# A change to a kernel

A Trainium2 kernel in raw Bass. Each change is traced through the code before it is run; then its result is given, and at the end why.

## The inputs

From the reference program:

~~~python
D_MODEL = 1024
BATCH = 1
SEQ = 1024
DEPTH = 2
A_HEADS = 4
A_QK_DIM = 64
A_V_DIM = 2 * A_QK_DIM
A_QK_COLS = A_HEADS * 2 * A_QK_DIM
A_WIDTH = A_HEADS * A_V_DIM
ROPE_THETA = 500000.0
ROPE_DIM = A_QK_DIM // 4
Q_BLOCK = 128
NEG_INF = -1e30
C_WIDTH = 512
CONV_WIDTH = 3
R_HEADS = 4
R_QK_DIM = 64
R_V_DIM = 2 * R_QK_DIM
R_QK_COLS = R_HEADS * R_QK_DIM
R_WIDTH = R_HEADS * R_V_DIM
R_CHUNK = 128
RET_THETA = 10000.0
N_BRANCH = 3
BRANCH_WIDTH = 512
EPS = 1e-6
SPLIT_SIZES = (A_QK_COLS, A_QK_COLS, A_WIDTH, A_WIDTH,
               C_WIDTH, C_WIDTH, C_WIDTH, C_WIDTH,
               R_QK_COLS, R_QK_COLS, R_WIDTH, R_WIDTH,
               N_BRANCH * D_MODEL)
IN_COLS = sum(SPLIT_SIZES)
D_MIX = D_MODEL
CONV_WIDTH_2 = D_MIX // 4
CONV_GROUPS = 4
CONV_K = 31
MLA_HEADS = 8
MLA_NOPE = 64
MLA_ROPE = 32
MLA_QK = MLA_NOPE + MLA_ROPE
MLA_V = 64
MLA_WIDTH = MLA_HEADS * MLA_V
Q_LORA = 768
KV_LORA = 256
ROPE_THETA_2 = 10000.0
SG_HEADS = 4
SG_CHUNK = 128
def setup_inputs(seed=0):
    out = dict(first_inputs(seed))
    for name, value in second_inputs(seed + 1).items():
        if name != "x":
            out[name + "_2"] = value
    return out
def setup_inputs(seed=0):
    import zlib
    import numpy as np
    out = dict(_drawn_inputs(seed))
    spreads = {}
    factors = {'attn_subln_g': 8.0,
     'final_norm_g': 3.452,
     'conv_b_2': 4.823,
     'conv_ln_g_2': 35.232,
     'conv_ln_b_2': 64.0,
     'conv_pw_b_2': 45.36,
     'q_norm_g_2': 4.593,
     'qk_q_g_2': 5.279,
     'qk_k_g_2': 4.459,
     'sg_ln_g_2': 64.0,
     'sg_ln_b_2': 200.0,
     'sg_b_2': 6.468,
     'branch_norm_g_2': 5.282}
    for name, (base, spread) in spreads.items():
        noise = np.random.default_rng([zlib.crc32(name.encode()), seed]).standard_normal(out[name].shape)
        drawn = base * np.exp(spread * noise) if base else spread * noise
        out[name] = __import__('jax').numpy.asarray(drawn.astype(out[name].dtype))
    for name, factor in factors.items():
        out[name] = (out[name] * factor).astype(out[name].dtype)
    return out
~~~

## The kernel

This version passes the check below. Parts that the changes do not touch are left out, as marked.

~~~python
from contextlib import ExitStack
import numpy as np
import concourse.bass as bass
from concourse import mybir
F32 = mybir.dt.float32
F32R = mybir.dt.float32r
BF16 = mybir.dt.bfloat16
ALU = mybir.AluOpType
ACT = mybir.ActivationFunctionType
AX_X = mybir.AxisListType.X
class Group:
    pass
P = 128
SEQ, D_MODEL, DEPTH = 1024, 1024, 2
KT = D_MODEL // P
NT = SEQ // P
HALF = SEQ // 2
EPS = 1e-6
NEG = -1e30
HEADS = 4
# ... lines 21 to 28 left out
B1_PRELUDE = [("q", 0, 0), ("q", 0, 1), ("sq", 0, 0), ("k", 0, 0), ("sq", 0, 1), ("k", 0, 1), ("sk", 0, 0),
              ("sk", 0, 1), ("v", 0, 0), ("v", 0, 1)]
B1_SLOTS = [([("vt", 0, 0)], [("q", 1, 0)]),
# ... lines 32 to 67 left out
def pieces(slots, heads, h, q, after):
    return [(p[0], h + p[1], p[2]) for p in slots[q][after]
            if 0 <= h + p[1] < heads and (len(p) == 3 or p[3] == (h == heads - 1))]
def all_pieces(prelude, slots, heads):
    out = list(prelude)
    for h in range(heads):
        for q in range(NT):
            out += pieces(slots, heads, h, q, 0) + pieces(slots, heads, h, q, 1)
    return out
def panels_of_block1():
    out = []
    for kind, h, half in all_pieces(B1_PRELUDE, B1_SLOTS, HEADS):
        if kind in ("q", "k", "v", "z") and half == 0:
# ... lines 81 to 85 left out
    for pr in range(HEADS // 2):
# ... lines 87 to 111 left out
    for kind, p, sd, half in all_pair_pieces():
        if kind in ("q", "kv"):
# ... lines 114 to 116 left out
def runs(panels):
    out, off = [], 0
    for p in range(0, len(panels), 2):
# ... lines 120 to 122 left out
        else:
            out.append([p, 1, sizes, off])
        off += sum(sizes)
    return out, off
def uses_of_block1():
    a = [("s", h, q, c) for h in range(HEADS) for q in range(NT) for c in (0, 1)]
# ... lines 129 to 145 left out
    a += [("cq", 0), ("cq", 1), ("cq", 2), ("cq", 3), ("pw", 0), ("pw", 1), ("zm", 0), ("zm", 1), ("sg", 0), ("sg", 1)]
    a += [("cq", 4), ("cq", 5), ("ckv", 0), ("ckv", 1), ("zm", 2), ("zm", 3)]
    t = ["cmean", "smean", "cvar", "svar", "cbn", ("vst", 0), ("vst", 1), "wgt", "sbn", "cqs", "kr", "ckvs",
         "krswap", "mbn"]
    a += [("s", p, i) for p in range(PAIRS) for i in range(STEPS)]
    return a, t
def uses_of_pairs():
# ... lines 153 to 169 stand in the diff
    def buf(self, use):
        return self.at[use] % self.buffers
    def filled(self, L, use, j=0):
# ... lines 173 to 186 stand in the diff
    def upto(self, L, k):
        return self.sem, L * self.per + k + self.before
class Chain:
    def __init__(self, sem, per_layer, base=0):
        self.sem, self.per, self.k, self.L, self.base = sem, per_layer, 0, 0, base
    def step(self, eng, ins):
        ins.then_inc(self.sem, 1)
        self.k += 1
        eng.wait_ge(self.sem, self.L * self.per + self.k + self.base)
    def layer(self, L):
        self.k, self.L = 0, L
# ... lines 198 to 237 left out
def build(nc, per1, per2, x, w1, par1, lamv, finalg, w2, par2, pww, sgw, sgb, consts, ropes, out, xs):
    counts = {}
    with ExitStack() as top:
        def sem(name):
            return top.enter_context(nc.semaphore(name))
        def sb(name, shape, dt=F32):
            return top.enter_context(nc.sbuf_tensor(name, shape, dt))
        X = sb("X", [P, KT, SEQ])
# ... lines 246 to 257 left out
        psA = top.enter_context(nc.psum_tensor("psA", [P, 2, SEQ], F32))
        psT = top.enter_context(nc.psum_tensor("psT", [P, 2, SEQ], F32))
# ... lines 260 to 264 left out
        env.maskb, env.rope, env.epsc, env.psA, env.psT = maskb, rope, epsc, psA, psT
# ... lines 266 to 270 left out
def three_pass_half(pe, dst, whi, wlo, rhi, rlo, nk, M, half, begun, arrived=None):
# ... lines 272 to 283 left out
def three_pass(pe, ps, whi, wlo, rhi, rlo, nk, M, begun, first=True, last=True, arrived=None,
# ... lines 285 to 287 left out
    for k in order:
        if arrived is not None:
            arrived(k)
        cols = slice(k * M, (k + 1) * M)
        for w, r, end in ((whi, rhi, False), (whi, rlo, False), (wlo, rhi, True)):
            for h in (0, 1):
                mm = pe.matmul(dst[h], w[:, cols], r[k][:, h * HALF:(h + 1) * HALF],
# ... lines 295 to 332 left out
def first_block(env, per, counts):
    nc, X, Hhi, Hlo, rope, ident, ones = env.nc, env.X, env.Hhi, env.Hlo, env.rope, env.ident, env.ones
    psA, psT, identb, maskb, epsc = env.psA, env.psT, env.identb, env.maskb, env.epsc
    SCALE = A_QK ** -0.5
    with ExitStack() as ctx:
        def sem(name):
            return ctx.enter_context(nc.semaphore("b1_" + name))
        def sb(name, shape, dt=F32):
            return ctx.enter_context(nc.sbuf_tensor("b1_" + name, shape, dt))
# ... lines 342 to 354 left out
        swapr = sb("swapr", [P, P])
        rtab = sb("rtab", [P, K.n - K.dmask])
        rowmax = sb("rowmax", [P, 2])
        negmax = sb("negmax", [P, 2, 2])
        rowsum = sb("rowsum", [P, 2, 2])
        inv = sb("inv", [P, 2, 2])
        credit = sb("credit", [P, 2])
# ... lines 362 to 372 stand in the diff
        s.w_loaded = [sem("w_loaded0"), sem("w_loaded1")]
        consts_in, params_in, mask_in = sem("consts_in"), sem("params_in"), sem("mask_in")
        x_in = [sem("x_in0"), sem("x_in1")]
        x_turned, setup = sem("x_turned"), sem("setup")
        rope_in = Tally(sem("rope_in"), 2 * 16)
        x_ready = Tally(sem("x_ready"), KT)
        out_filled = Tally(sem("out_filled"), KT)
# ... lines 380 to 385 left out
        rotated = Tally(sem("rotated"), 4 * HEADS)
        nmax = Tally(sem("nmax"), HEADS * NT)
        mixed = Tally(sem("mixed"), HEADS * NT)
        a_sq, a_rs, a_out = (Tally(sem(n), 2 * HEADS) for n in ("a_sq", "a_rs", "a_out"))
        b_hi, b_lo = (Tally(sem(n), 2 * HEADS + 2 * B1_TILES) for n in ("b_hi", "b_lo"))
        merged = Tally(sem("merged"), 2 * KT)
        c_out = Tally(sem("c_out"), B1_TILES)
        rk_scaled, r_rot = Tally(sem("rk_scaled"), HEADS // 2), Tally(sem("r_rot"), HEADS)
        r_sq, r_rs, r_out = (Tally(sem(n), HEADS) for n in ("r_sq", "r_rs", "r_out"))
        m_hi, m_lo = Tally(sem("m_hi"), KT), Tally(sem("m_lo"), KT)
        f_sum, f_rs = sem("f_sum"), sem("f_rs")
        dve_step = Chain(sem("dve_step"), per.get("d1", 1), 2)
# ... lines 398 to 400 left out
        WT = X[:, 0:4].rearrange("p a b -> p (a b)").rearrange("p (k q) -> p k q", k=NT)
        PR = [[X[:, 4], X[:, 5]], [X[:, 6], X[:, 7]]]
        TMP, ROT = upad[:, 2:2 + HALF], upad[:, 2 + HALF:]
        SQSUM = wk[:, 7]
        Q, KK, V, R_ROT = wk[:, 0], wk[:, 1], wk[:, 2], wk[:, 7]
        RSQ, R_RAWQ, R_RAWK, R_RAWV = upad[:, 2:], rraw[:, 0], wk[:, 5], rraw[:, 1]
        KZ, SM, KS, ST, QX = wk[:, 4], wk[:, 4], wk[:, 5], wk[:, 6], wk[:, 7]
        DM = rtab[:, 0:HEADS * P].rearrange("p (h c) -> p h c", h=HEADS)
# ... lines 409 to 419 left out
        def head_rows(h):
            return slice((h % 2) * A_QK, (h % 2 + 1) * A_QK)
        def ring_of(use):
            return (A, psA) if use in A.at else (T, psT)
        block = ctx.enter_context(nc.Block())
# ... lines 425 to 439 left out
        def _(pe):
            def panel(L, name, rhi, rlo, nk=KT, j=0, arrived=None):
# ... lines 442 to 446 left out
                else:
                    if A.before(name):
                        pe.wait_ge(*A.room(L, name, j))
                    dst, done = psA[:, A.buf(name)], A.filled_sem
                three_pass(pe, dst, env.Whi[:, p % 2], env.Wlo[:, p % 2], [rhi[:, k] for k in range(nk)],
                           [rlo[:, k] for k in range(nk)], nk, P, s.panel_begun, arrived=arrived).then_inc(done, 1)
            def full(dst, lhsT, rhs, start=True, stop=True):
                for h in (0, 1):
                    c = slice(h * HALF, (h + 1) * HALF)
                    mm = pe.matmul(dst[:, c], lhsT, rhs[:, c], start=start, stop=stop)
                return mm
            def turn(dst, src, blocks):
                for i in range(blocks):
                    mm = pe.transpose(dst[:, i * P:(i + 1) * P], src[:, i * P:(i + 1) * P], ident[:])
                return mm
            def swap(L, use, raw, mat, raw_tile):
                pe.wait_ge(*A.drained(L, raw))
                if T.before(use):
                    pe.wait_ge(*T.room(L, use))
                full(psT[:, T.buf(use)], mat[:], raw_tile).then_inc(T.filled_sem, 1)
            def scores(L, h, q):
                n = (q + 1) * P
                for c in (0, 1):
                    use = ("s", h, q, c)
                    if A.before(use):
                        pe.wait_ge(*A.room(L, use))
                if q == 0:
                    pe.wait_ge(*rotated.upto(L, 4 * h + 4))
                for k0 in range(0, n, HALF):
                    k1 = min(n, k0 + HALF)
                    for c in (0, 1):
                        dst, rows = psA[:, A.buf(("s", h, q, c))], slice(c * A_QK, (c + 1) * A_QK)
                        pe.matmul(dst[:, k0:k1], AQ[h % 2][rows, q * P:n], AK[h % 2][rows, k0:k1], start=True,
                                  stop=k1 < n)
                for c in (0, 1):
                    dst = psA[:, A.buf(("s", h, q, c))]
                    pe.matmul(dst[:, q * P:n], identb[:], maskb[:], start=False, stop=True)\
                        .then_inc(A.filled_sem, 1)
            def piece(L, use):
                def arrived(k):
# ... lines 487 to 493 stand in the diff
                if F.before(use):
                    pe.wait_ge(*F.room(L, use))
                if kind in ("q", "k", "v", "z"):
                    mm = three_pass_half(pe, psF, env.Whi[:, p % 2], env.Wlo[:, p % 2],
                                         [Hhi[:, k] for k in range(KT)], [Hlo[:, k] for k in range(KT)], KT, P,
                                         half, None if half else s.panel_begun, arrived if use == B1_PRELUDE[0] else None)
                elif kind in ("sq", "sk"):
                    mm = pe.matmul(psF, swapa[:], RAW[:, c], start=True, stop=True)
                elif kind == "vt":
                    mm = turn(psF, RAW[:, c], NT // 2)
                else:
                    pe.wait_ge(*a_sq.upto(L, 2 * h + half + 1))
# ... lines 506 to 513 stand in the diff
                    c0 = max(0, k - 4 * g) * P
                    mm = pe.matmul(psAV[:, c0:], AVAL[h % 2][:, k * P:(k + 1) * P], WT[:, k, c0:],
                                   start=k == 0, stop=k == 4 * g + 3)
                mm.then_inc(AV.filled_sem, 1)
            def attention(L):
                for use in B1_PRELUDE:
                    piece(L, use)
                scores(L, 0, 0)
                for h in range(HEADS):
                    for q in range(NT):
                        if q + 1 < NT:
                            scores(L, h, q + 1)
                        elif h + 1 < HEADS:
                            scores(L, h + 1, 0)
                        for use in pieces(B1_SLOTS, HEADS, h, q, 0):
                            piece(L, use)
                        if q == 4:
# ... lines 531 to 540 stand in the diff
                piece(L, ("ss", HEADS - 1, 1))
            def merge(L, i):
                with pe.Fori(0, KT) as j:
                    panel(L, ("gate", i, 0), Hhi, Hlo, j=j)
                    pe.wait_ge(*b_lo.upto(L, (8, 12)[i]))
                    pe.wait_ge(*b_hi.upto(L, (8, 12)[i]))
                    panel(L, ("branch", i, 0), Bhi, Blo, B1_TILES, j=j)
            def turn_keys(L, pr):
                use = ("ks", pr)
                pe.wait_ge(*rk_scaled.upto(L, pr + 1))
                pe.wait_ge(*T.room(L, use))
                turn(psT[:, T.buf(use)], KZ, NT).then_inc(T.filled_sem, 1)
            def turn_values(L, h):
                use = ("rvt", h)
                pe.wait_ge(*A.drained(L, ("rv", h)))
                pe.wait_ge(*T.room(L, use))
                turn(psT[:, T.buf(use)], R_RAWV, NT).then_inc(T.filled_sem, 1)
            def chunk_scores(L, h):
# ... lines 559 to 561 left out
                pe.wait_ge(*ring.room(L, use))
                for n in range(NT):
                    c = slice(n * P, (n + 1) * P)
                    mm = pe.matmul(ps[:, ring.buf(use), c], KK[rows, c], Q[rows, c], start=True, stop=True)
                mm.then_inc(ring.filled_sem, 1)
            def chunk_states(L, h):
# ... lines 568 to 571 left out
                pe.wait_ge(*T.room(L, use))
                for n in range(NT - 1):
                    mm = pe.matmul(psT[rows, T.buf(use), n * P:(n + 1) * P],
                                   KS[:, n * P + (h % 2) * A_QK:n * P + (h % 2 + 1) * A_QK],
                                   V[:, n * P:(n + 1) * P], start=True, stop=True)
                mm.then_inc(T.filled_sem, 1)
            def chunk_outputs(L, h):
                use, rows = ("ro", h), head_rows(h)
                ring, ps = ring_of(use)
                pe.wait_ge(*ring.room(L, use))
                pe.wait_ge(*ring_of(("rs", h))[0].drained(L, ("rs", h)))
                pe.wait_ge(*T.drained(L, ("kv", h)))
                for n in range(NT):
                    c = slice(n * P, (n + 1) * P)
# ... lines 586 to 588 left out
                mm.then_inc(ring.filled_sem, 1)
            def head_squares(L, h):
                use = ("rss", h)
                pe.wait_ge(*r_sq.upto(L, h + 1))
                pe.wait_ge(*T.room(L, use))
                full(psT[:, T.buf(use)], ones[:], RSQ).then_inc(T.filled_sem, 1)
            pe.wait_ge(consts_in, 64)
            for t in range(NT):
# ... lines 597 to 599 left out
                turn(psA[:, t % 2], wk[:, 2 + t % 2], KT).then_inc(x_turned, 1)
            pe.wait_ge(setup, 1)
            with pe.Fori(0, DEPTH) as L:
                pe.wait_ge(*sq_added.upto(L, KT))
                full(psT[:, 0], ones[:], SQSUM).then_inc(summed.sem, 1)
# ... lines 605 to 665 left out
            full(psT[:, 0], ones[:], SQSUM).then_inc(summed.sem, 1)
        @block.scalar
        def _(act):
            def root(L, use, dst, mean, done, cols=SEQ):
                act.wait_ge(*T.filled(L, use))
                act.activation(dst, psT[:, T.buf(use), 0:cols], ACT.Ln, bias=epsc[:, 0:1], scale=mean)\
                    .then_inc(T.freed(use), 1)
                act.wait_ge(*T.drained(L, use))
                act.activation(dst, dst, ACT.Exp, scale=-0.5).then_inc(done, 1)
            def take(L, use, dst, func=ACT.Copy, j=0):
                act.wait_ge(*A.filled(L, use, j))
                act.activation(dst, psA[:, A.buf(use)], func).then_inc(A.freed(use), 1)
            def exps(L, h, q):
                act.wait_ge(*nmax.upto(L, h * NT + q + 1))
                n = (q + 1) * P
                for c in (0, 1):
                    use = ("s", h, q, c)
                    act.activation(PR[q % 2][c][:, 0:n], psA[:, A.buf(use), 0:n], ACT.Exp,
                                   bias=negmax[:, q % 2, c:c + 1], scale=SCALE,
# ... lines 685 to 691 stand in the diff
                        act.wait_ge(*rotated.upto(L, 4 * h + half + (1 if kind == "k" else 3)))
                    act.activation(RAW[:, c], psF, ACT.Copy).then_inc(F.freed(use), 1)
                elif kind == "z":
                    act.wait_ge(*F.filled(L, use))
                    if h:
                        act.wait_ge(*a_out.upto(L, 2 * h - 1 + half))
                    act.activation(Z[:, c], psF, ACT.Silu).then_inc(F.freed(use), 1)
                    act.preload_act_table_set("natural_log_exp_and_others")
                elif kind == "ss":
                    n = 2 * h + half
                    act.wait_ge(*F.filled(L, use))
                    act.activation(TMP, psF, ACT.Ln, bias=epsc[:, 0:1], scale=1.0 / P).then_inc(F.freed(use), 1)
                    act.wait_ge(*F.drained(L, use))
                    act.activation(TMP, TMP, ACT.Exp, scale=-0.5).then_inc(a_rs.sem, 1)
            def split(L, h, half):
                c = slice(half * HALF, (half + 1) * HALF)
                act.wait_ge(*a_out.upto(L, 2 * h + half + 1))
                act.activation(Bhi[:, h, c], TMP, ACT.Copy).then_inc(b_hi.sem, 1)
            def values(L, h, g):
                act.wait_ge(*AV.filled(L, (h, g)))
                if (h, g) != (0, 0):
                    act.wait_ge(*b_lo.upto(L, 2 * h + g))
                act.activation(TMP, psAV, ACT.Square).then_inc(a_sq.sem, 1)
            def attention(L):
                act.preload_act_table_set("natural_log_exp_and_others")
                for use in B1_PRELUDE:
# ... lines 718 to 720 left out
                for h in range(HEADS):
                    for q in range(NT):
                        if q + 1 < NT:
                            exps(L, h, q + 1)
                        elif h + 1 < HEADS:
                            exps(L, h + 1, 0)
                        for use in late:
                            piece(L, use)
                        for use in pieces(B1_SLOTS, HEADS, h, q, 0):
                            piece(L, use)
                        if q == 4:
# ... lines 732 to 741 stand in the diff
                        for use in pieces(B1_SLOTS, HEADS, h, q, 1):
                            if use[0] == "ss":
                                late.append(use)
                            else:
                                piece(L, use)
                values(L, HEADS - 1, 1)
                piece(L, ("ss", HEADS - 1, 1))
                split(L, HEADS - 1, 1)
            def gates(L, i):
                with act.Fori(0, KT // 2) as jj:
                    for b in (0, 1):
                        use = ("gate", i, b)
                        act.wait_ge(*A.drained(L, ("branch", i, 0), jj * 2 + b - 2))
                        act.wait_ge(*A.filled(L, use, jj * 2))
                        act.activation(wk[:, b], psA[:, A.buf(use)], ACT.Sigmoid).then_inc(A.freed(use), 1)
            def keys(L, pr):
                act.wait_ge(*T.filled(L, ("ks", pr)))
                act.activation(KS, psT[:, T.buf(("ks", pr))], ACT.Copy).then_inc(T.freed(("ks", pr)), 1)
            def head_norm(L, h):
# ... lines 761 to 763 left out
                act.wait_ge(*ring.filled(L, use))
# ... lines 765 to 769 left out
                act.activation(Bhi[:, h], RSQ, ACT.Copy).then_inc(b_hi.sem, 1)
# ... lines 771 to 776 left out
            with act.Fori(0, DEPTH) as L:
# ... lines 778 to 783 left out
                act_step.step(act, act.activation(wk[:, 2], psT[:, 0], ACT.Ln, bias=epsc[:, 0:1],
                                                  scale=1.0 / D_MODEL))
                act.activation(wk[:, 2], wk[:, 2], ACT.Exp, scale=-0.5).then_inc(rstd.sem, 1)
                for j in range(KT):
                    act.wait_ge(*h_scaled.upto(L, j + 1))
                    act.activation(Hhi[:, j], X[:, j], ACT.Copy).then_inc(h_hi.sem, 1)
# ... lines 790 to 793 left out
                act.wait_ge(*rotated.upto(L, 4 * HEADS))
                act.dma_start(rope[:], env.ropes[1]).then_inc(rope_in.sem, 16)
                gates(L, 0)
                for c in range(B1_TILES):
# ... lines 798 to 805 left out
                    act.activation(Bhi[:, c], wk[:, 7], ACT.Copy).then_inc(b_hi.sem, 1)
# ... lines 807 to 829 left out
                for j in range(KT):
                    act.wait_ge(*merged.upto(L, KT + j + 1))
                    act.activation(Hhi[:, j], X[:, j], ACT.Copy).then_inc(m_hi.sem, 1)
# ... lines 833 to 841 left out
            act.activation(wk[:, 2], psT[:, 0], ACT.Ln, bias=epsc[:, 0:1], scale=1.0 / D_MODEL).then_inc(f_sum, 1)
# ... lines 843 to 845 left out
        def _(dve):
            def step(ins):
                dve_step.step(dve, ins)
            def rotate(L, use, raw, raw_tile, dst, done):
                dve.wait_ge(*A.drained(L, raw))
                step(dve.tensor_tensor(dst, raw_tile, rope[:, 0], ALU.mult))
                dve.wait_ge(*T.filled(L, use))
                dve.tensor_tensor(R_ROT, psT[:, T.buf(use)], rope[:, 1], ALU.mult).then_inc(T.freed(use), 1)
                dve.wait_ge(*T.drained(L, use))
                dve.tensor_tensor(dst, dst, R_ROT, ALU.add).then_inc(done, 1)
            def maxima(L, h, q):
                n = (q + 1) * P
                for c in (0, 1):
                    use = ("s", h, q, c)
                    dve.wait_ge(*A.filled(L, use))
                    step(dve.reduce_max(rowmax[:, c:c + 1], psA[:, A.buf(use), 0:n], AX_X))
                dve.tensor_scalar(negmax[:, q % 2], rowmax[:], -SCALE, None, ALU.mult).then_inc(nmax.sem, 1)
            def mix(L, h, q):
                n = (q + 1) * P
                p0, p1 = PR[q % 2][0][:, 0:n], PR[q % 2][1][:, 0:n]
                dve.wait_ge(*A.drained(L, ("s", h, q, 0)))
                dve.wait_ge(*A.drained(L, ("s", h, q, 1)))
                step(dve.reciprocal(inv[:, q % 2], rowsum[:, q % 2]))
                step(dve.tensor_scalar(p1, p1, inv[:, q % 2, 1:2], lam[:, 4:5], ALU.mult, ALU.mult))
                dve.scalar_tensor_tensor(out=p0, in0=p0, scalar=inv[:, q % 2, 0:1], in1=p1, op0=ALU.mult, op1=ALU.add)\
# ... lines 871 to 877 stand in the diff
                    dve.tensor_tensor(ROT, psF, rope[:, 1, c], ALU.mult).then_inc(F.freed(use), 1)
                    step(dve.tensor_tensor(dst, RAW[:, c], rope[:, 0, c], ALU.mult))
                    dve.wait_ge(*F.drained(L, use))
                    dve.tensor_tensor(dst, dst, ROT, ALU.add).then_inc(rotated.sem, 1)
                    dve.wait_ge(*rotated.upto(L, 4 * h + half + (1 if kind == "sq" else 3)))
                elif kind == "vt":
                    dve.wait_ge(*F.filled(L, use))
                    dve.tensor_copy(AVAL[h % 2][:, c], psF).then_inc(F.freed(use), 1)
                elif kind == "ss":
                    n = 2 * h + half
                    dve.wait_ge(*a_rs.upto(L, n + 1))
                    dve.scalar_tensor_tensor(out=TMP, in0=psAV, scalar=gcol[:, 0:1], in1=TMP, op0=ALU.mult,
                                             op1=ALU.mult).then_inc(AV.freed((h, half)), 1)
                    dve.wait_ge(*AV.drained(L, (h, half)))
                    dve.wait_ge(*F.drained(L, ("z", h, half)))
                    dve.tensor_tensor(TMP, TMP, Z[:, c], ALU.mult).then_inc(a_out.sem, 1)
            def split(L, h, half):
                c = slice(half * HALF, (half + 1) * HALF)
# ... lines 896 to 898 left out
            def attention(L):
                for use in B1_PRELUDE:
# ... lines 901 to 903 left out
                for h in range(HEADS):
                    for q in range(NT):
# ... lines 906 to 908 left out
                        elif h + 1 < HEADS:
# ... lines 910 to 913 left out
                        for after in (0, 1):
                            for use in pieces(B1_SLOTS, HEADS, h, q, after):
                                if use[0] == "ss":
                                    late.append(use)
# ... lines 918 to 921 left out
                piece(L, ("ss", HEADS - 1, 1))
                split(L, HEADS - 1, 1)
            def merge(L, i):
                with dve.Fori(0, KT // 2) as jj:
                    for b in (0, 1):
                        use, j = ("branch", i, b), jj * 2 + b
                        dve.wait_ge(*A.filled(L, use, jj * 2))
                        dve.wait_ge(*A.drained(L, ("gate", i, b), jj * 2))
                        if i == 0:
                            dve.tensor_tensor(tile_of(X, j), wk[:, b], psA[:, A.buf(use)], ALU.mult)\
                                .then_inc(A.freed(use), 1)
                        else:
                            dve.tensor_tensor(wk[:, 2 + b], wk[:, b], psA[:, A.buf(use)], ALU.mult)\
                                .then_inc(A.freed(use), 1)
# ... lines 936 to 938 left out
            def last_merge(L):
                dve.wait_ge(*merged.upto(L, KT))
                for j in range(KT + 1):
                    if j < KT:
                        use = ("branch", 2, j)
                        dve.wait_ge(*A.filled(L, use))
                        dve.wait_ge(*A.drained(L, ("gate", 2, j)))
                        dve.tensor_tensor(wk[:, j], wk[:, j], psA[:, A.buf(use)], ALU.mult)\
                            .then_inc(A.freed(use), 1)
# ... lines 948 to 953 left out
            def values(L, h):
                use = ("rvt", h)
                dve.wait_ge(*T.filled(L, use))
                dve.tensor_copy(V, psT[:, T.buf(use)]).then_inc(T.freed(use), 1)
            def masked(L, h):
                use = ("rs", h)
                ring, ps = ring_of(use)
                dve.wait_ge(*ring.filled(L, use))
                dve.tensor_tensor(by_chunk(SM), by_chunk(ps[:, ring.buf(use)]), every_chunk(DM[:, h]), ALU.mult)\
                    .then_inc(ring.freed(use), 1)
            def states(L, h):
# ... lines 965 to 967 left out
                dve.wait_ge(*T.filled(L, use))
                step(dve.tensor_copy(ST[rows, P:2 * P], kv[rows, 0:P]))
                for n in range(1, NT - 1):
                    ins = dve.scalar_tensor_tensor(out=ST[rows, (n + 1) * P:(n + 2) * P],
# ... lines 972 to 975 left out
                    else:
                        ins.then_inc(T.freed(use), 1)
            def head_tail(L, h):
# ... lines 979 to 981 left out
                dve.tensor_tensor(RSQ, ps[:, ring.buf(use)], RSQ, ALU.mult).then_inc(ring.freed(use), 1)
# ... lines 983 to 1011 left out
            with dve.Fori(0, DEPTH) as L:
# ... lines 1013 to 1038 left out
                for c in range(B1_TILES):
                    dve.wait_ge(*A.filled(L, ("cc", c)))
                    dve.wait_ge(*A.drained(L, ("cx", c)))
                    dve.tensor_tensor(upad[:, 2:], psA[:, A.buf(("cc", c))], wk[:, 4], ALU.mult)\
                        .then_inc(A.freed(("cc", c)), 1)
# ... lines 1044 to 1099 left out
def second_block(env, per, counts):
    nc, X, Hhi, Hlo, rope, ident, ones = env.nc, env.X, env.Hhi, env.Hlo, env.rope, env.ident, env.ones
    psA, psT, identb, maskb, epsc = env.psA, env.psT, env.identb, env.maskb, env.epsc
    SCALE = M_QK ** -0.5
    with ExitStack() as ctx:
        def sem(name):
            return ctx.enter_context(nc.semaphore("b2_" + name))
        def sb(name, shape, dt=F32):
            return ctx.enter_context(nc.sbuf_tensor("b2_" + name, shape, dt))
# ... lines 1109 to 1125 left out
        A = Ring("b2A", a_uses, lambda n: ctx.enter_context(nc.semaphore(n)))
        T = Ring("b2T", t_uses, lambda n: ctx.enter_context(nc.semaphore(n)))
        tp, av, f = uses_of_pairs()
        TP = Ring("b2TP", tp, lambda n: ctx.enter_context(nc.semaphore(n)), 1)
        AV = Ring("b2AV", av, lambda n: ctx.enter_context(nc.semaphore(n)), 1)
        F = Ring("b2F", f, lambda n: ctx.enter_context(nc.semaphore(n)), 1)
        psTP, psAV, psF = psT[:, 0], psT[:, 1, 0:HALF], psT[:, 1, HALF:]
# ... lines 1133 to 1165 left out
        dve_step = Chain(sem("dve_step"), per.get("d2", 1), 3)
# ... lines 1167 to 1176 left out
        Q, PR = [wk[:, 4], wk[:, 5]], [wk[:, 10], wk[:, 11]]
# ... lines 1178 to 1185 left out
        WT = [t.rearrange("p a b -> p (a b)").rearrange("p (k q) -> p k q", k=NT) for t in (X[:, 2:6], wk[:, 14:18])]
# ... lines 1187 to 1210 left out
        def _(pe):
            def panel(L, name, nk=KT, M=P, j=0, tiles=None, dst=None, done=None, first=True, last=True, arrived=None,
# ... lines 1213 to 1215 left out
                if dst is None:
                    if A.before(name):
                        pe.wait_ge(*A.room(L, name, j))
                    dst, done = psA[:, A.buf(name)], A.filled_sem
# ... lines 1220 to 1230 left out
            def turn(dst, src, blocks):
                for i in range(blocks):
                    mm = pe.transpose(dst[:, i * P:(i + 1) * P], src[:, i * P:(i + 1) * P], ident[:])
                return mm
            def pair_sum(L, use, tiles):
                pe.wait_ge(*T.room(L, use))
                full(psT[:, T.buf(use)], ones[:], tiles[0], True, False)
                full(psT[:, T.buf(use)], ones[:], tiles[1], False, True).then_inc(T.filled_sem, 1)
            def total(L, use, sums):
                pe.wait_ge(*T.room(L, use))
                full(psT[:, T.buf(use)], ones[:], sums).then_inc(T.filled_sem, 1)
            def scores(L, p, i):
                q, sd = i // 2, i % 2
                use, keys = ("s", p, i), (K0[p % 2][sd], K1[sd])
                pe.wait_ge(*A.room(L, use))
# ... lines 1246 to 1249 left out
                for g in range(q // 4 + 1):
                    k0, k1 = g * HALF, min(n, (g + 1) * HALF)
                    pe.matmul(dst[:, k0:k1], Q[sd][:, q * P:n], keys[g][:, 0:k1 - k0], start=True, stop=k1 < n)
                pe.matmul(dst[:, q * P:n], identb[:], maskb[:], start=False, stop=True).then_inc(A.filled_sem, 1)
            def piece(L, use):
# ... lines 1255 to 1264 left out
                elif kind == "st":
                    pe.wait_ge(*F.drained(L, ("q", p, sd, half)))
                else:
                    pe.wait_ge(*F.drained(L, ("kv", p, sd, half)))
                if F.before(use):
                    pe.wait_ge(*F.room(L, use))
# ... lines 1271 to 1287 left out
                mm.then_inc(F.filled_sem, 1)
            def values(L, p, g):
                pe.wait_ge(*TP.drained(L, (p, 8 * g + 7)))
                pe.wait_ge(*F.drained(L, ("vt", p, 1, g)))
                if AV.before((p, g)):
                    pe.wait_ge(*AV.room(L, (p, g)))
# ... lines 1294 to 1299 left out
                mm.then_inc(AV.filled_sem, 1)
            def attention(L):
# ... lines 1302 to 1305 left out
                for p in range(PAIRS):
                    for i in range(STEPS):
# ... lines 1308 to 1317 left out
                        if TP.before((p, i)):
                            pe.wait_ge(*TP.room(L, (p, i)))
                        pe.wait_ge(*mixed.upto(L, p * STEPS + i + 1))
                        turn(psTP, PR[i % 2], i // 2 + 1).then_inc(TP.filled_sem, 1)
# ... lines 1322 to 1324 left out
            with pe.Fori(0, DEPTH) as L:
                pe.wait_ge(*sq_added.upto(L, KT))
                full(psT[:, 0], ones[:], SQSUM).then_inc(summed.sem, 1)
# ... lines 1328 to 1347 left out
                for m in (0, 1):
                    pe.wait_ge(*A.room(L, ("pw", m)))
# ... lines 1350 to 1352 left out
                    mm.then_inc(A.filled_sem, 1)
# ... lines 1354 to 1356 left out
                for t in (0, 1):
                    pe.wait_ge(*s_act.upto(L, t + 1))
                    pe.wait_ge(*T.room(L, ("vst", t)))
                    turn(psT[:, T.buf(("vst", t))], VG[:, t], NT).then_inc(T.filled_sem, 1)
                pe.wait_ge(*T.room(L, "wgt"))
                for g in range(4):
                    mm = pe.transpose(psT[:, T.buf("wgt"), g * P:(g + 1) * P], sgw[:, g], ident[:])
                mm.then_inc(T.filled_sem, 1)
                panel(L, ("zm", 1))
                pe.wait_ge(*T.drained(L, "wgt"))
                for t in (0, 1):
                    pe.wait_ge(*T.drained(L, ("vst", t)))
                    pe.wait_ge(*A.room(L, ("sg", t)))
# ... lines 1370 to 1374 left out
                    mm.then_inc(A.filled_sem, 1)
# ... lines 1376 to 1383 left out
                pe.wait_ge(*T.room(L, "kr"))
                panel(L, ("kr", 0), KT // 2, P, dst=psT[:, T.buf("kr")], last=False)
                panel(L, ("kr", 1), KT // 2, P, tiles=range(KT // 2, KT), dst=psT[:, T.buf("kr")],
                      done=T.filled_sem, first=False)
# ... lines 1388 to 1391 left out
                pe.wait_ge(*T.room(L, "krswap"))
                full(psT[BOTH, T.buf("krswap")], swapm[QK, :], KR[QK]).then_inc(T.filled_sem, 1)
                panel(L, ("zm", 3), tile_read=h_read.sem)
                pe.wait_ge(*T.room(L, "mbn"))
                attention(L)
                pe.wait_ge(*m_added.upto(L, 3))
                full(psT[:, T.buf("mbn")], ones[:], MSUM).then_inc(T.filled_sem, 1)
# ... lines 1399 to 1411 left out
        def _(act):
            def root(L, use, dst, mean, done, rows=slice(0, P)):
                act.preload_act_table_set("natural_log_exp_and_others")
                act.wait_ge(*T.filled(L, use))
                act.activation(dst[rows], psT[rows, T.buf(use)], ACT.Ln, bias=epsc[rows, 0:1], scale=mean)\
                    .then_inc(T.freed(use), 1)
                act.wait_ge(*T.drained(L, use))
                act.activation(dst[rows], dst[rows], ACT.Exp, scale=-0.5).then_inc(done, 1)
            def take(L, use, dst, func=ACT.Copy):
                act.wait_ge(*A.filled(L, use))
                act.activation(dst, psA[:, A.buf(use)], func).then_inc(A.freed(use), 1)
# ... lines 1423 to 1433 left out
            def exps(L, p, i):
# ... lines 1435 to 1437 left out
                act.activation(PR[sd][:, 0:n], psA[:, A.buf(use), 0:n], ACT.Exp, bias=negmax[:, sd:sd + 1],
                               scale=q_root[:, p % 2, sd, 1, q:q + 1], accum_out=rowsum[:, sd:sd + 1])\
                    .then_inc(A.freed(use), 1)
            def piece(L, use):
# ... lines 1442 to 1445 left out
                act.wait_ge(*F.filled(L, use))
                if kind == "q":
                    act.activation(QSQ[QK], psF[QK], ACT.Square)
                    act.activation(Q[sd][:, c], psF, ACT.Copy, scale=cur[:, C2.qg:C2.qg + 1]).then_inc(F.freed(use), 1)
                elif kind == "kv":
# ... lines 1451 to 1453 left out
                    act.activation(RAWKV, psF, ACT.Copy).then_inc(F.freed(use), 1)
                elif kind == "st":
                    r = half_root[:, sd, half]
                    act.activation(r, psF[:, 0:NT // 2], ACT.Ln, bias=epsc[:, 0:1], scale=1.0 / M_QK)\
                        .then_inc(F.freed(use), 1)
                    act.wait_ge(*F.drained(L, use))
                    act.activation(r, r, ACT.Exp, scale=-0.5).then_inc(q_rs.sem, 1)
                elif kind == "ks":
                    act.activation(RK, psF, ACT.Ln, bias=epsc[:, 0:1], scale=1.0 / M_QK).then_inc(F.freed(use), 1)
                    act.wait_ge(*F.drained(L, use))
# ... lines 1464 to 1468 left out
            def attention(L):
# ... lines 1470 to 1472 left out
                for p in range(PAIRS):
                    for i in range(STEPS):
# ... lines 1475 to 1481 left out
                        act.wait_ge(*TP.filled(L, (p, i)))
                        act.activation(WT[i % 2][:, 0:q + 1, (q % 4) * P:(q % 4 + 1) * P],
                                       psTP[:, 0:(q + 1) * P].rearrange("p (k c) -> p k c", c=P),
                                       ACT.Copy).then_inc(TP.freed((p, i)), 1)
# ... lines 1486 to 1490 left out
                        if p == PAIRS - 1 and i in (6, 8, 10, 12):
                            j = Y_ORDER[i // 2 - 3]
                            act.activation(Hhi[:, j], X[:, j], ACT.Copy).then_inc(y_hi.sem, 1)
# ... lines 1494 to 1498 left out
            with act.Fori(0, DEPTH) as L:
# ... lines 1500 to 1513 left out
                for j in range(KT):
                    act.wait_ge(*h_scaled.upto(L, j + 1))
                    act.activation(Hhi[:, j], X[:, j], ACT.Copy).then_inc(h_hi.sem, 1)
# ... lines 1517 to 1600 left out
        def _(dve):
            def step(ins):
# ... lines 1603 to 1620 left out
            def taps(L, t, k0, k1):
# ... lines 1622 to 1625 left out
                for k in range(max(k0, 1), k1):
                    ins = dve.scalar_tensor_tensor(out=YC[:, t], in0=ypad[:, t, k:k + SEQ],
# ... lines 1628 to 1872 left out
    for col, size, half in ((K.swapa, 64, 8), (K.swapr, 64, 32)):
# ... lines 1874 to 1896 left out
    for n, inv, half, size, base in ((0, inv_a, 8, 64, 0), (1, inv_r, 32, 64, 0), (2, inv_m, 16, 128, 64)):
# ... lines 1898 to 1970 left out
~~~

## The check

Each version is built for the chip and then run in the instruction-level simulator with its race detector on. The run must end, and the outputs must be finite and agree with the reference within bounds. A version can fail by a data race, a semaphore race, a deadlock, NaN or inf, wrong values, a read of memory that it has not written, or a refusal by the build. The simulator fills memory that was never written with NaN and refuses most reads of bytes that still belong to an earlier tile. The race detector takes semaphore waits and drains, with what follows from them, as order. Queue order serves between TensorE's matmuls and transposes, except in the row-tile case below; on another engine it does not order a compute instruction's write after an earlier compute instruction's read, whatever the distance. It also counts as data races, when nothing orders them, two engines on one PSUM bank and 32-partition quadrant, reads included; two matmuls from different row tiles of one tiling mode into one bank and quadrant; and two Pool instructions in which different Q7 cores both read or both write the same 16 partitions, the cores being counted from each operand's start partition. A wait on an engine's compute instruction covers its earlier compute instructions. Most reads of SBUF or PSUM bytes last written under another tensor's name are refused, padding included.

## Change 1, to the kernel above

~~~diff
--- before.py
+++ after.py
@@ -153,17 +153,20 @@
     tp = [(p, i) for p in range(PAIRS) for i in range(STEPS)]
     av = [(p, g) for p in range(PAIRS) for g in (0, 1)]
     return tp, av, all_pair_pieces()
+def turns(*step):
+    return [("t", *step, part) for part in range(step[-1] // 4 + 1)]
 def uses_of_attention(prelude, slots, heads):
-    tp = [(h, q) for h in range(heads) for q in range(NT)]
     av = [(h, g) for h in range(heads) for g in (0, 1)]
-    f = all_pieces(prelude, slots, heads)
-    if ("ss", heads - 2, 1) in f:
-        f.append(("ss", heads - 1, 1))
-    return tp, av, f
+    f = list(prelude)
+    for h in range(heads):
+        for q in range(NT):
+            f += pieces(slots, heads, h, q, 0) + turns(h, q) + pieces(slots, heads, h, q, 1)
+    f.append(("ss", heads - 1, 1))
+    return av, f
 class Ring:
     def __init__(self, name, uses, sem, buffers=2):
-        assert len(uses) % buffers == 0, (name, len(uses))
         self.n, self.buffers = len(uses), buffers
+        self.per = [len(uses[b::buffers]) for b in range(buffers)]
         self.at = {u: i for i, u in enumerate(uses)}
         self.filled_sem = sem(f"{name}_filled")
         self.drained_sem = [sem(f"{name}{b}_drained") for b in range(buffers)]
@@ -173,14 +176,17 @@
         return self.filled_sem, L * self.n + self.at[use] + 1 + 2 * j
     def drained(self, L, use, j=0):
         u = self.at[use]
-        return self.drained_sem[u % self.buffers], L * (self.n // self.buffers) + u // self.buffers + 1 + j
+        return self.drained_sem[u % self.buffers], L * self.per[u % self.buffers] + u // self.buffers + 1 + j
     def before(self, use):
         return self.at[use] >= self.buffers
     def room(self, L, use, j=0):
         u = self.at[use]
-        return self.drained_sem[u % self.buffers], L * (self.n // self.buffers) + u // self.buffers + j
+        return self.drained_sem[u % self.buffers], L * self.per[u % self.buffers] + u // self.buffers + j
     def freed(self, use):
         return self.drained_sem[self.at[use] % self.buffers]
+    def last_of(self, *uses):
+        return [max((u for u in uses if self.buf(u) == b), key=self.at.get)
+                for b in sorted({self.buf(u) for u in uses})]
 class Tally:
     def __init__(self, sem, per_layer, before=0):
         self.sem, self.per, self.before = sem, per_layer, before
@@ -362,11 +368,13 @@
         a_uses, t_uses = uses_of_block1()
         A = Ring("b1A", a_uses, lambda n: ctx.enter_context(nc.semaphore(n)))
         T = Ring("b1T", t_uses, lambda n: ctx.enter_context(nc.semaphore(n)))
-        tp, av, f = uses_of_attention(B1_PRELUDE, B1_SLOTS, HEADS)
-        TP = Ring("b1TP", tp, lambda n: ctx.enter_context(nc.semaphore(n)), 1)
+        av, f = uses_of_attention(B1_PRELUDE, B1_SLOTS, HEADS)
         AV = Ring("b1AV", av, lambda n: ctx.enter_context(nc.semaphore(n)), 1)
-        F = Ring("b1F", f, lambda n: ctx.enter_context(nc.semaphore(n)), 1)
-        psTP, psAV, psF = psT[:, 0], psT[:, 1, 0:HALF], psT[:, 1, HALF:]
+        F = Ring("b1F", f, lambda n: ctx.enter_context(nc.semaphore(n)), 3)
+        psAV = psT[:, 1, HALF:]
+        def bank(use):
+            b = F.buf(use)
+            return psT[:, b // 2, b % 2 * HALF:(b % 2 + 1) * HALF]
         NP = len(P1)
         s = Group()
         s.credit, s.w_split, s.w_hi, s.panel_begun = credit, sem("w_split"), sem("w_hi"), sem("panel_begun")
@@ -487,7 +495,7 @@
                     pe.wait_ge(*h_hi.upto(L, k + 1))
                     pe.wait_ge(*h_lo.upto(L, k + 1))
                 kind, h, half = use
-                c = slice(half * HALF, (half + 1) * HALF)
+                c, psF = slice(half * HALF, (half + 1) * HALF), bank(use)
                 if kind in ("q", "k", "v", "z"):
                     p = PAN1[("a" + kind, h)]
                     pe.wait_ge(s.w_split, L * NP + p + 3)
@@ -506,8 +514,8 @@
                     mm = pe.matmul(psF, ones[:], TMP, start=True, stop=True)
                 mm.then_inc(F.filled_sem, 1)
             def values(L, h, g):
-                pe.wait_ge(*TP.drained(L, (h, 4 * g + 3)))
-                pe.wait_ge(*F.drained(L, ("vt", h, 1)))
+                for use in F.last_of(("t", h, 4 * g + 3, g), ("vt", h, 1)):
+                    pe.wait_ge(*F.drained(L, use))
                 if AV.before((h, g)):
                     pe.wait_ge(*AV.room(L, (h, g)))
                 for k in range(4 * g + 4):
@@ -531,10 +539,11 @@
                             values(L, h, 0)
                         if q == 0 and h:
                             values(L, h - 1, 1)
-                        if TP.before((h, q)):
-                            pe.wait_ge(*TP.room(L, (h, q)))
                         pe.wait_ge(*mixed.upto(L, h * NT + q + 1))
-                        turn(psTP, PR[q % 2][0], q + 1).then_inc(TP.filled_sem, 1)
+                        for use in turns(h, q):
+                            k0 = 4 * use[-1]
+                            pe.wait_ge(*F.room(L, use))
+                            turn(bank(use), PR[q % 2][0][:, k0 * P:], min(4, q + 1 - k0)).then_inc(F.filled_sem, 1)
                         for use in pieces(B1_SLOTS, HEADS, h, q, 1):
                             piece(L, use)
                 values(L, HEADS - 1, 1)
@@ -685,7 +694,7 @@
                                    accum_out=rowsum[:, q % 2, c:c + 1]).then_inc(A.freed(use), 1)
             def piece(L, use):
                 kind, h, half = use
-                c = slice(half * HALF, (half + 1) * HALF)
+                c, psF = slice(half * HALF, (half + 1) * HALF), bank(use)
                 if kind in ("q", "k", "v"):
                     act.wait_ge(*F.filled(L, use))
                     if kind != "q":
@@ -732,10 +741,12 @@
                             values(L, h, 0)
                         if q == 0 and h:
                             values(L, h - 1, 1)
-                        act.wait_ge(*TP.filled(L, (h, q)))
-                        act.activation(WT[:, 0:q + 1, (q % 4) * P:(q % 4 + 1) * P],
-                                       psTP[:, 0:(q + 1) * P].rearrange("p (k c) -> p k c", c=P),
-                                       ACT.Copy).then_inc(TP.freed((h, q)), 1)
+                        for use in turns(h, q):
+                            k0, k1 = 4 * use[-1], min(q + 1, 4 * use[-1] + 4)
+                            act.wait_ge(*F.filled(L, use))
+                            act.activation(WT[:, k0:k1, (q % 4) * P:(q % 4 + 1) * P],
+                                           bank(use)[:, 0:(k1 - k0) * P].rearrange("p (k c) -> p k c", c=P),
+                                           ACT.Copy).then_inc(F.freed(use), 1)
                         for _, head, half in late:
                             split(L, head, half)
                         late = []
@@ -871,7 +882,7 @@
                     .then_inc(mixed.sem, 1)
             def piece(L, use):
                 kind, h, half = use
-                c = slice(half * HALF, (half + 1) * HALF)
+                c, psF = slice(half * HALF, (half + 1) * HALF), bank(use)
                 if kind in ("sq", "sk"):
                     dst = (AQ if kind == "sq" else AK)[h % 2][:, c]
                     dve.wait_ge(*F.filled(L, use))
~~~

### Trace

1. The diff, hunk by hunk.
 - `turns` and `uses_of_attention`: the `("t",h,q,part)` uses join `f`, in the order pieces-0, turns, pieces-1; the TP list goes away.
 - `Ring`: `per` per buffer replaces `n // buffers`; `drained` and `room` use it; `last_of` is new.
 - Set-up: F has 3 buffers. `bank(use)` gives `psT[:,0,0:512]`, `psT[:,0,512:]` or `psT[:,1,0:512]`; `psAV` moves to `psT[:,1,512:]`.
 - PE `piece`: `psF` is `bank(use)`. PE `values`: waits from `last_of`.
 - PE turns: at most 4 blocks for each part, into an F bank.
 - ACT `piece`, ACT turns into `WT`, DVE `piece`: the same bank selection.

2. Banks. `psT` is [128, 2, 1024] fp32, so each half row is 2 KiB, one bank. F takes three and AV the fourth, so no two share a bank. A turn part writes at most 4*128 = 512 columns, one bank. For q=5: part 0 has min(4,6)=4 blocks and part 1 has min(4,2)=2, with ACT writing `WT` rows 0..3 and 4..5. Shapes match on both sides, and the engines remain TensorE writing PSUM with ScalarE and VectorE reading it. Closed.

3. Ring counts. `filled_sem` rises once per use in PE order, and `f` lists uses in PE order. For index u, `drained` waits for `L*per[b]+u//3+1` on semaphore b. With 10 prelude uses, index 10 is buffer 1 and waits for 3 earlier drains (1, 4, 7). Could two engines' increments on one drained semaphore swap? Use u+3 is filled only after PE has waited for u's drain, so increments within a buffer are chained. Unequal buffer totals are covered by `per`. Closed.

4. `values`. For g=0 the named turn is `("t",h,3,0)`, and 3//4+1 = 1 part, so it exists; for g=1 it is `("t",h,7,1)`, the second of two. Turns are drained by ACT in order, so this wait covers the earlier `WT` writes. If the turn and `("vt",h,1)` share a buffer, the later one's drain implies the earlier's, which PE has already waited for. Closed.

5. Layer boundary. The first three uses skip the room wait. Could the write of `psT[:,0]` collide with ACT's read of the square sum? The first piece calls `arrived(k)`, waiting for `h_hi`, which ACT issues after its read of `psT[:,0]`. Closed for that bank. The drain of earlier contents of `psT[:,1,0:512]` lies in left-out lines.

6. What else did the old room wait order? With one F buffer, `F.room` made PE wait until every earlier F use was drained. The drain of a `q`, `k` or `v` piece is ACT's `act.activation(RAW[:, c], psF, ACT.Copy).then_inc(F.freed(use), 1)`, which is also the write of `RAW`. PE reads `RAW` here: `mm = pe.matmul(psF, swapa[:], RAW[:, c], start=True, stop=True)` for sq/sk and `mm = turn(psF, RAW[:, c], NT // 2)` for vt. Is there another wait on that drain? The diff prints lines 487 to 493 of `piece` and the listing continues to its end: the waits are `arrived` (only the first use), `w_split` (only q, k, v, z), `F.before`/`F.room`, and `a_sq` (only ss). None names the raw use.

7. Running the prelude by hand, layer 0:
 - index 0 `q00`: bank 0, no room wait; PE fills to 1; ACT copies to `RAW[:,0:512]` and increments drained0.
 - index 1 `q01`: bank 1, no room wait; its other waits concern weights and begin no earlier than the same panel's. Nothing waits on ACT's copy of `q00`.
 - index 2 `sq00`: bank 2. `before` is `2 >= 3`, false, so there is no wait at all. PE then reads `RAW[:,0:512]`.
 - index 3 `k00`: room on bank 0, count 1, so `q00` is drained, but only after `sq00` has been issued.
 - index 4 `sq01`: room on bank 1, count 1, so `q01` is drained. Ordered, by the spacing alone.
 - index 6 `sk00`: bank 0, count 2, so `k00` (index 3) is drained. Ordered.
 - index 7 `sk01`: bank 1, count 2, so `sq01` (index 4) is drained. Its producer `k01` is index 5, bank 2, and is not waited for.
 
 Thus `sq00` and `sk01` read `RAW` halves with no wait on the ACT write.

8. Is the order supplied indirectly? For `sq00`, PE's waits so far in the prelude are `h_hi`, `h_lo` and `w_split`. `h_hi` is an ACT semaphore, but it is raised before the prelude copies on ACT, and the later copy is not covered by it. `w_split` concerns weights, with a threshold the same for `q00` and `q01` (`L*NP + p + 3`, one panel), and it was already met for `q00`, which precedes the copy. The copy itself waits for `q00` to be filled. So nothing PE waits for can follow that copy. The architecture page of the Trainium skill says engines run in parallel and meet only through semaphores, so PE queue order says nothing about an ACT write.

9. Later pieces. The first slot is `vt(0,0)` at index 10, bank 1, count 3, so `sk01` (index 7) is drained. Its source `v00` is index 8, bank 2, with no wait. The same gap occurs, and later ones depend on how the turns fall.

10. What value does the read of `sq00` find? Between it and `q00` lies `q01` of 8*3 = 24 matmuls with 512 columns each. The TensorE page gives about 216 ns warm for each isolated one, so some 5 µs, while a 512-column ACTIVATE takes about 0.6 µs. The copy has likely landed, so a read of unwritten `RAW` is unlikely; values would probably even be right. The detector, however, counts only waits and drains.

11. Deadlock. A late `ss` holds one bank until ACT's next iteration. It needs `scores` of the next step, which PE issues directly after the slot, and old single-buffer F forbade any F use between. The turn parts come after that point on PE. No cycle shows in the printed lines.

12. Weighing. The bank layout, counts, `values` waits and slot order close. The certain fault is the `RAW` write by ScalarE against the TensorE read in `sq00`, unordered on every schedule, with `sk01` and `vt00` like it. The forecast is a data race, in the prelude of the first layer.

Verdict before the run: it fails with a data race (chance of passing: 4 in 100).

### Result

The version failed with a data race.

~~~text
RaceCondition: Single-core race (core 0)
READ(b1_wk) without proper synchronization with prior op WRITE(b1_wk) which is Activation instruction #22, but this READ is only synchronized with Activation instructions through #20.
Prior Instruction I-5391 : ACT Activation wait:S[b1F_filled]>=R[Activation_tmp_5388] out=[dt.float32@b1_wk_set+7168:[[8192, 128], [1, 512]]] in=[dt.float32@psT_set:[[2048, 128], [1, 512]], 0, 1, 0] func=ActivationFunctionType.Copy  update:S[b1F0_drained]++1
Current Instruction I-802 :  PE Matmult out=[dt.float32@psT_set+1024:[[2048, 128], [1, 512]]] in=[dt.float32@b1_wk_set+7168:[[8192, 128], [1, 512]], dt.float32@b1_swapa_set:[[128, 128], [1, 128]]] start_tensor_calc=True stop_tensor_calc=True tile_size=(128, 128) tile_position=(0, 0)  update:S[b1F_filled]++1
  F
~~~

## Trying a fix

Step 7 found this fault: instruction I-5391 is the ScalarE copy of `q00` into `RAW[:,0:512]`, and the PE read I-802 is `sq00`, covered only through Activation #20, not #22. Each swap and each `vt` must wait for its raw use's drain; steps 7 and 9 give the sites.

~~~diff
--- before.py
+++ after.py
@@ -507,6 +507,8 @@
                                          half, None if half else s.panel_begun, arrived if use == B1_PRELUDE[0] else None)
                 elif kind in ("sq", "sk"):
+                    pe.wait_ge(*F.drained(L, (kind[1], h, half)))
                     mm = pe.matmul(psF, swapa[:], RAW[:, c], start=True, stop=True)
                 elif kind == "vt":
+                    pe.wait_ge(*F.drained(L, ("v", h, half)))
                     mm = turn(psF, RAW[:, c], NT // 2)
                 else:
~~~

The named drain is the increment of the `RAW` copy itself, so each PE read, and the VectorE read behind its fill, is ordered after that write. The count is fixed because the bank's next fill waits for the same drain. The old single buffer forced the same waits, so a deadlock is unlikely. The remaining risk is a fault hidden behind this one, such as a bank reused at a boundary in left-out lines; a pass is likely. Chance of passing: 86 in 100.

The patched version passed the check.

The pass confirms that the raw drains close the message's race. It does not test the `vt` hunk alone, and the patched version was not run on a chip. The patch cures the fault: PE waits for the ScalarE copies that it reads, and three buffers stay. It gives up only the unsafe overlap of those reads with their copies. By step 7's own counts the new waits at `sq01` and `sk00` repeat an order that the room wait already gives; those at `sq00` and `sk01` are the ones that the prelude lacked. The `vt` hunk rests on step 9, so "each `vt` must wait" is not shown: before `vt00` the `scores(L, 0, 1)` room wait likely covers `v00`, a reading that rests on left-out lines.

## Why change 1 failed

The rule comes from the message and the check: only waits and drains order engines. The architecture page of the Trainium skill agrees that engines meet only through semaphores. Before the change, the one-buffer `F.room` wait also ordered the `RAW` copies; with three buffers it covers only the use three back and those chained before it.

A chip is exposed too: between `k01` and `sk01` PE has just one `sk00` matmul, so `sk01` may well read old `RAW` bytes (not run).

The trace in hindsight. Steps 6 to 8 decided it: for the swaps of the prelude, room was the only wait that covered the raw copy, and `sq00` has none. The counts of step 7 hold when recomputed. Step 9 is likely false on "The same gap occurs", and step 12 on "`vt00` like it": before `vt00`, `scores(L, 0, 1)` waits for room behind `("s",0,0,c)`, which ACT's exps drain. They likely follow the prelude copies on ACT, so that wait likely covers `v00`; the call of `exps(L, 0, 0)` is left out. Step 10 rested on the left-out body of `three_pass_half` for its 24 matmuls, and weighed `sq00` alone. The gap at `sk01` is closed in the patched version by the wait for the drain of `k01`. The passing run also settles the doubts of steps 5 and 11, in the simulator.

To carry over. When a ring goes from one buffer to several, list each operand whose producer was ordered only by the room wait, here `RAW` behind `F.room`, and recount which earlier use the new room count still covers.
